# A change to a kernel

A Trainium2 kernel in Tile for eight cores. Each change is traced through the code before it is run; then its result is given, and at the end why.

## The inputs

From the reference program:

~~~python
D_MODEL = 1024
BATCH = 1
SEQ = 512
DEPTH = 1
D_RNN = 1024
RNN_BLOCKS = 4
RNN_BW = D_RNN // RNN_BLOCKS
CONV_W = 4
LRU_C = 8.0
ATT_GROUPS = ((128, 1), (512, 4), (2048, 16))
N_GROUPS = len(ATT_GROUPS)
ATT_HEADS = 8
ATT_HEAD_DIM = 64
ATT_W = ATT_HEADS * ATT_HEAD_DIM
ATT_BLOCK = 128
OFF_XR = 0
OFF_YR = OFF_XR + D_RNN
OFF_Q = OFF_YR + D_RNN
OFF_K = OFF_Q + N_GROUPS * ATT_W
OFF_V = OFF_K + N_GROUPS * ATT_W
OFF_GA = OFF_V + N_GROUPS * ATT_W
OFF_GB = OFF_GA + D_MODEL
N_IN = OFF_GB + D_MODEL
N_EXPERTS = 32
TOP_K = 4
D_FF = D_MODEL
SWIGLU_ALPHA = 1.702
SWIGLU_LIMIT = 7.0
MOE_BLOCK = 128
PLE_DIM = 256
ALPHA = (2.0 * DEPTH) ** 0.25
BETA = (8.0 * DEPTH) ** -0.25
LN_EPS = 1e-5
kernel_name = 'hybrid_rglru_dilated_attn_moe_deepnorm'
_first_inputs = setup_float32
_narrow_inputs = setup_float32
~~~

The reference program's inputs, by name, type and shape, before any split over the cores:

~~~text
x: bfloat16 [1, 512, 1024]
p: bfloat16 [1, 1, 512, 256]
w_in: bfloat16 [1, 1024, 8704]
conv_w: bfloat16 [1, 4, 1024]
conv_b: bfloat16 [1, 1024]
w_rg: bfloat16 [1, 4, 256, 256]
b_rg: bfloat16 [1, 1024]
w_ig: bfloat16 [1, 4, 256, 256]
b_ig: bfloat16 [1, 1024]
lru_lambda: bfloat16 [1, 1024]
w_rnn_out: bfloat16 [1, 1024, 1024]
w_att_out: bfloat16 [1, 512, 1024]
w_out: bfloat16 [1, 1024, 1024]
ln1_g: bfloat16 [1, 1024]
ln1_b: bfloat16 [1, 1024]
w_router: bfloat16 [1, 1024, 32]
b_router: bfloat16 [1, 32]
w_gate: bfloat16 [1, 32, 1024, 1024]
b_gate: bfloat16 [1, 32, 1024]
w_up: bfloat16 [1, 32, 1024, 1024]
b_up: bfloat16 [1, 32, 1024]
w_down: bfloat16 [1, 32, 1024, 1024]
b_down: bfloat16 [1, 32, 1024]
ln2_g: bfloat16 [1, 1024]
ln2_b: bfloat16 [1, 1024]
w_ple: bfloat16 [1, 256, 1024]
w_ple_gate: bfloat16 [1, 1024, 1024]
b_ple_gate: bfloat16 [1, 1024]
ln3_g: bfloat16 [1, 1024]
ln3_b: bfloat16 [1, 1024]
~~~

## The kernel

This version passes the check below.

~~~python
from contextlib import ExitStack
import numpy as np
import ml_dtypes
import concourse.bass as bass
from concourse import mybir
BF = mybir.dt.bfloat16
I32 = mybir.dt.int32
F32 = mybir.dt.float32
ACT = mybir.ActivationFunctionType
ALU = mybir.AluOpType
AX = mybir.AxisListType
ALPHA = 2.0 ** 0.25
EPS = 1e-5
GROUPS = [list(range(8))]
NEG = -1.0e30
OFF_YR, OFF_Q, OFF_K, OFF_V, OFF_GA, OFF_GB = 1024, 2048, 3584, 5120, 6656, 7680
WBUFS = 16
INFLIGHT = 4
NWARM = 10
CAP = 128
ALL = ("core_a", "core_b", "hbm")
def input_shard_spec():
    return {
        "p": (None, None, ALL, None),
        "conv_w": (None, None, ("core_a", "core_b")),
        "conv_b": (None, ("core_a", "core_b")),
        "w_rg": (None, ("core_a", "core_b"), None, "hbm"),
        "w_ig": (None, ("core_a", "core_b"), None, "hbm"),
        "b_rg": (None, ALL),
        "b_ig": (None, ALL),
        "lru_lambda": (None, ALL),
        "w_gate": (None, ALL, None, None),
        "w_up": (None, ALL, None, None),
        "w_down": (None, ALL, None, None),
        "b_gate": (None, ALL, None),
        "b_up": (None, ALL, None),
    }
def _constants():
    i = np.arange(128)
    cols = {}
    cols["ident"] = np.eye(128)
    cols["tri"] = (i[:, None] < i[None, :]).astype(np.float32)
    cols["ones"] = np.ones((128, 128))
    cols["iota"] = np.tile(i[None, :], (128, 1))
    sel = np.zeros((128, 4, 64))
    for b in range(4):
        for a in range(16):
            sel[a::16, b, b * 16 + a] = 1.0
    cols["sel"] = sel.reshape(128, 256)
    cols["pair"] = 0.5 * (i[:, None] % 64 == i[None, :] % 64)
    causal = i[:, None] >= i[None, :]
    cols["m2"] = np.where(causal & ((i[:, None] - i[None, :]) % 4 == 0), 0.0, NEG)
    return cols
def kernel(tc, ins, outs):
    nc = tc.nc
    pid = nc.partition_id()
    cols = _constants()
    offs, pos = {}, 0
    for k_, v_ in cols.items():
        offs[k_] = (pos, v_.shape[1])
        pos += v_.shape[1]
    table = nc.inline_tensor(np.concatenate(list(cols.values()), 1).astype(ml_dtypes.bfloat16))
    with ExitStack() as es:
        cp = es.enter_context(tc.tile_pool(name="cp", bufs=1))
        wp = es.enter_context(tc.tile_pool(name="wp", bufs=WBUFS))
        ex = es.enter_context(tc.tile_pool(name="ex", bufs=1))
        mix = tc.tile_pool(name="mix", bufs=1)
        mx = mix.__enter__()
        ps = tc.tile_pool(name="ps", bufs=4, space=bass.MemoryType.PSUM)
        pp = ps.__enter__()
        def c(name):
            o, n = offs[name]
            return consts[:, o:o + n]
        def f2k(name):
            return mx.tile([128, 512], F32, name=name, tag="f2k", bufs=6)
        def mmt():
            return pp.tile([128, 512], F32, name="mm")
        def tpt():
            return pp.tile([128, 1024], BF, name="tp", tag="mm")
        consts = cp.tile([128, pos], BF, name="consts")
        ident = consts[:, 0:128]
        xs = [mx.tile([128, 1024], BF, name=f"xs{r}", tag="f2k", bufs=6) for r in range(4)]
        x_v = ins["x"][0].rearrange("(i r) d -> i r d", r=4)
        w_in = ins["w_in"][0]
        def load_cols(dst, off, n, eng):
            eng.dma_start(out=dst, in_=w_in[:, bass.ds(off, n)].rearrange("(k p) c -> p k c", p=128))
        vrow = ex.tile([128, 128], BF, name="vrow")
        warm = mx.tile([128, 512], BF, name="warm", tag="f2k", bufs=6)
        nc.vector.memset(warm[:], 0.0)
        vrow2 = mx.tile([128, 128], BF, name="vrow2")
        nc.vector.memset(vrow2[:], 0.0)
        nc.vector.memset(vrow[:], 0.0)
        nc.scalar.dma_start(out=ident, in_=table[:, 0:128])
        for r in range(4):
            nc.sync.dma_start(out=xs[r][:], in_=x_v[:, r, :])
        nc.scalar.copy(warm[0:1, 0:1], warm[0:1, 1:2])
        nc.scalar.dma_start(out=vrow2[0:8, :], in_=ins["conv_w"][0].rearrange("k (h p) -> (k h) p", p=128))
        nc.scalar.dma_start(out=vrow2[8:10, :], in_=ins["conv_b"][:, :].rearrange("o (h p) -> (o h) p", p=128))
        nc.gpsimd.dma_start(out=vrow2[10:11, :], in_=ins["b_rg"][:, :])
        nc.gpsimd.dma_start(out=vrow2[11:12, :], in_=ins["b_ig"][:, :])
        nc.gpsimd.dma_start(out=vrow2[12:13, :], in_=ins["lru_lambda"][:, :])
        wxr = mx.tile([128, 8, 256], BF, name="wxr")
        wq01 = mx.tile([128, 8, 128], BF, name="wq01", tag="wz", bufs=3)
        wk01 = mx.tile([128, 8, 128], BF, name="wk01", tag="wz", bufs=3)
        wyr = mx.tile([128, 8, 128], BF, name="wyr", tag="wz", bufs=3)
        wqk2 = mx.tile([128, 8, 128], BF, name="wqk2")
        wv = mx.tile([128, 8, 192], BF, name="wv")
        wga = mx.tile([128, 8, 128], BF, name="wga")
        wgb = mx.tile([128, 8, 128], BF, name="wgb")
        wrg = mx.tile([128, 2, 128], BF, name="wrg")
        wig = mx.tile([128, 2, 128], BF, name="wig")
        load_cols(wxr, (pid // 2) * 256, 256, nc.sync)
        for g in range(2):
            load_cols(wq01[:, :, g * 64:(g + 1) * 64], OFF_Q + g * 512 + pid * 64, 64, nc.sync)
        for g in range(2):
            load_cols(wk01[:, :, g * 64:(g + 1) * 64], OFF_K + g * 512 + pid * 64, 64, nc.sync)
        load_cols(wqk2[:, :, 0:64], OFF_Q + 2 * 512 + pid * 64, 64, nc.sync)
        load_cols(wqk2[:, :, 64:128], OFF_K + 2 * 512 + pid * 64, 64, nc.sync)
        nc.sync.dma_start(out=consts[:, 128:], in_=table[:, 128:])
        nc.gpsimd.dma_start(out=wrg[:], in_=ins["w_rg"][0, 0].rearrange("(k p) c -> p k c", p=128))
        nc.gpsimd.dma_start(out=wig[:], in_=ins["w_ig"][0, 0].rearrange("(k p) c -> p k c", p=128))
        for g in range(3):
            load_cols(wv[:, :, g * 64:(g + 1) * 64], OFF_V + g * 512 + pid * 64, 64, nc.sync)
        load_cols(wga, OFF_GA + pid * 128, 128, nc.sync)
        load_cols(wyr, OFF_YR + pid * 128, 128, nc.sync)
        load_cols(wgb, OFF_GB + pid * 128, 128, nc.sync)
        nc.gpsimd.dma_start(out=vrow[0:32, :], in_=ins["b_gate"][0].rearrange("e (j p) -> (e j) p", p=128))
        nc.gpsimd.dma_start(out=vrow[32:64, :], in_=ins["b_up"][0].rearrange("e (j p) -> (e j) p", p=128))
        flight = []
        def piece(dst, src):
            d = nc.sync.dma_start(out=dst, in_=src)
            if len(flight) >= INFLIGHT:
                tc.add_manual_dep(d.ins, flight[-INFLIGHT].ins.name,
                                  mybir.DependencyInfo(mybir.DependencyClass.Sync, mybir.DependencyReason.DATA),
                                  reason="bulk loads in flight")
            flight.append(d)
        def half(src, q):
            w = wp.tile([128, 8, 512], BF, name="w")
            v = src[:, q * 512:(q + 1) * 512].rearrange("(k p) n -> p k n", p=128)
            for k in range(0, 8, 2):
                piece(w[:, k:k + 2, :], v[:, k:k + 2, :])
            return w
        def big(src):
            return [half(src, q) for q in range(2)]
        def cols_of(w, k, j):
            return w[j // 4][:, k, (j % 4) * 128:(j % 4 + 1) * 128]
        w_rnn = big(ins["w_rnn_out"][0])
        w_att = wp.tile([128, 4, 1024], BF, name="w")
        for b in range(4):
            piece(w_att[:, b, :], ins["w_att_out"][0].rearrange("(r b a) n -> b r a n", r=8, b=4)[b])
        w_out = big(ins["w_out"][0])
        xr = mx.tile([128, 2, 515], BF, name="xr")
        k0 = mx.tile([128, 512], BF, name="k0")
        k1 = mx.tile([128, 512], BF, name="k1")
        nc.vector.memset(xr[:, :, 0:3], 0.0)
        nc.vector.memset(k0[64:128, :], 0.0)
        nc.vector.memset(k1[0:64, :], 0.0)
        m0 = mx.tile([128, 4, 512], BF, name="m0")
        m1 = mx.tile([128, 128], BF, name="m1")
        nc.gpsimd.memset(m0[:], 0.0)
        nc.gpsimd.memset(m1[:], 0.0)
        fill = nc.gpsimd.to_reg(NEG)
        for r in range(4):
            mv_ = m0[:, r, :].rearrange("p (r j) -> p r j", r=4)
            nc.gpsimd.affine_select(mv_, mv_, [[-1, 4], [-4, 128]], ALU.is_ge, fill, base=r, channel_multiplier=4)
            nc.gpsimd.affine_select(mv_, mv_, [[1, 4], [4, 128]], ALU.is_ge, fill, base=128 - r, channel_multiplier=-4)
        nc.gpsimd.affine_select(m1[:], m1[:], [[-1, 128]], ALU.is_ge, fill, base=0, channel_multiplier=1)
        def own_tokens(dst, src, eng):
            for q in range(2):
                eng.dma_start(out=dst[q * 64:(q + 1) * 64, :], in_=src[:, q * 512:(q + 1) * 512])
        x_own = mx.tile([128, 512], BF, name="x_own")
        own_tokens(x_own, ins["x"][0, bass.ds(pid * 64, 64), :], nc.gpsimd)
        def vec_rows(pool, nm):
            tl = pool.tile([128, 512], BF, name=nm)
            own_tokens(tl, ins[nm][:, :].to_broadcast([64, 1024]), nc.gpsimd)
            return tl
        ln1 = (vec_rows(mx, "ln1_g"), vec_rows(mx, "ln1_b"))
        wr = ex.tile([128, 8, 32], BF, name="wr")
        nc.gpsimd.dma_start(out=wr[:], in_=ins["w_router"][0].rearrange("(k p) e -> p k e", p=128))
        br = ex.tile([1, 32], BF, name="br")
        nc.gpsimd.dma_start(out=br[:], in_=ins["b_router"][:, :])
        mhalf = ex.tile([128, 1], F32, name="mhalf")
        nc.vector.memset(mhalf[:], -0.5)
        quarter = mx.tile([128, 1], F32, name="quarter")
        nc.vector.memset(quarter[:], 0.25)
        ew = [[], [], [], []]
        def load_gate_up(e):
            g_, u_ = ins["w_gate"][0, e], ins["w_up"][0, e]
            g0, u0 = half(g_, 0), half(u_, 0)
            ew[e] += [[g0, half(g_, 1)], [u0, half(u_, 1)]]
        load_gate_up(0)
        load_gate_up(1)
        ew[0].append(big(ins["w_down"][0, 0]))
        vec = mx.tile([128, 13], F32, name="vec")
        sm = mx.tile([128, 8], F32, name="sm")
        diag = mx.tile([128, 8, 128], BF, name="diag")
        xT = mx.tile([128, 8, 512], BF, name="xT")
        xc = mx.tile([128, 2, 512], BF, name="xc")
        qA = mx.tile([128, 512], BF, name="qA")
        qC = mx.tile([64, 512], BF, name="qC")
        k2 = mx.tile([64, 512], BF, name="k2")
        vv = mx.tile([128, 4, 192], BF, name="vv")
        sg = mx.tile([128, 2, 512], BF, name="sg")
        hp = mx.tile([128, 512], BF, name="hp")
        oT = mx.tile([64, 512], BF, name="oT")
        oT_v = oT[:].rearrange("p (i r) -> p r i", r=4)
        def dil(tl, r):
            return tl.rearrange("p (i r) -> p r i", r=4)[:, r, :]
        def zmm(out, wt):
            for k in range(8):
                nc.tensor.matmul(out, lhsT=wt[:, k, :], rhs=xT[:, k, :], start=(k == 0), stop=(k == 7))
        front = tc.manual_schedule(engines={mybir.EngineType.PE, mybir.EngineType.Pool})
        front.__enter__()
        pw = mmt()
        for i in range(NWARM):
            nc.tensor.matmul(pw[:], lhsT=warm[:, 0:128], rhs=warm[:], start=True, stop=True)
        for r in range(4):
            tp = tpt()
            for k in range(8):
                nc.tensor.transpose(tp[:, k * 128:(k + 1) * 128], xs[r][:, k * 128:(k + 1) * 128], ident)
            for h, cp_ in ((0, nc.vector.tensor_copy), (1, nc.scalar.copy)):
                cp_(xT[:, h * 4:(h + 1) * 4, :].rearrange("p k (i r) -> p k r i", r=4)[:, :, r, :],
                    tp[:, h * 512:(h + 1) * 512].rearrange("p (k i) -> p k i", k=4))
        for h in range(2):
            pz = mmt()
            zmm(pz[:], wxr[:, :, h * 128:(h + 1) * 128])
            nc.scalar.copy(xr[:, h, 3:515], pz[:])
        pz = mmt()
        zmm(pz[:], wq01)
        nc.vector.tensor_copy(qA[:], pz[:])
        tp = tpt()
        nc.tensor.transpose(tp[:, 0:128], vrow2[:], ident)
        nc.vector.tensor_copy(vec[:], tp[:, 0:13])
        for q in range(8):
            nc.vector.tensor_scalar(diag[:, q, :], ident, vec[:, q:q + 1], None, ALU.mult)
        pz = mmt()
        zmm(pz[:], wk01)
        nc.vector.tensor_copy(k0[0:64, :], pz[0:64, :])
        nc.vector.tensor_copy(k1[64:128, :], pz[64:128, :])
        for h in range(2):
            pz = mmt()
            for k in range(4):
                nc.tensor.matmul(pz[:], lhsT=diag[:, 2 * k + h, :], rhs=xr[:, h, k:k + 512], start=(k == 0), stop=(k == 3))
            nc.scalar.activation(xc[:, h, :], pz[:], ACT.Identity, bias=vec[:, 8 + h:9 + h])
        lam = vec[:, 12:13]
        nc.scalar.activation(sm[:, 0:1], lam, ACT.Abs)
        nc.scalar.activation(sm[:, 1:2], sm[:, 0:1], ACT.Exp, scale=-1.0)
        nc.scalar.activation(sm[:, 2:3], sm[:, 1:2], ACT.Ln, bias=1.0)
        nc.vector.tensor_scalar(sm[:, 3:4], lam, -1.0, 0.0, ALU.mult, ALU.max)
        nc.vector.tensor_add(sm[:, 4:5], sm[:, 2:3], sm[:, 3:4])
        nc.vector.tensor_scalar(sm[:, 5:6], sm[:, 4:5], -4.0, None, ALU.mult)
        nc.vector.tensor_scalar(sm[:, 6:8], vec[:, 10:12], 0.5, None, ALU.mult)
        pz = mmt()
        zmm(pz[:], wqk2)
        nc.vector.tensor_copy(qC[:], pz[0:64, :])
        nc.vector.tensor_copy(k2[:], pz[64:128, :])
        sc = {}
        def scores(r):
            s = sc[r] = pp.tile([128, 1024], F32, name="s", bufs=2)
            nc.tensor.matmul(s[:, 0:512], lhsT=ident, rhs=m0[:, r, :], start=True, stop=False)
            nc.tensor.matmul(s[:, 0:512], lhsT=dil(qA[:], r), rhs=k0[:].rearrange("p (j r) -> p r j", r=4), start=False, stop=True)
            nc.tensor.matmul(s[:, 512:640], lhsT=ident, rhs=m1[:], start=True, stop=False)
            nc.tensor.matmul(s[:, 512:640], lhsT=dil(qA[:], r), rhs=dil(k1[:], r), start=False, stop=True)
            nc.tensor.matmul(s[:, 640:768], lhsT=ident, rhs=c("m2"), start=True, stop=False)
            nc.tensor.matmul(s[:, 640:768], lhsT=dil(qC[:], r), rhs=dil(k2[:], r), start=False, stop=True)
            st = mx.tile([128, 4], F32, name="st", bufs=2)
            nc.vector.tensor_reduce(st[:, 0:1], s[:, 0:768], AX.X, ALU.max)
            nc.vector.tensor_scalar(st[:, 1:2], st[:, 0:1], -0.125, None, ALU.mult)
            pe = mx.tile([128, 768], BF, name="pe", tag="wz", bufs=3)
            nc.scalar.activation(pe[:], s[:, 0:768], ACT.Exp, bias=st[:, 1:2], scale=0.125, accum_out=st[:, 2:3])
            nc.vector.reciprocal(st[:, 3:4], st[:, 2:3])
            nc.vector.tensor_scalar(pe[:], pe[:], st[:, 3:4], None, ALU.mult)
            sc[r] = pe
        def probs_T(r):
            tp = tpt()
            for j in range(6):
                nc.tensor.transpose(tp[:, j * 128:(j + 1) * 128], sc[r][:, j * 128:(j + 1) * 128], ident)
            pt = mx.tile([128, 768], BF, name="pt", tag="wz", bufs=3)
            nc.scalar.copy(pt[:], tp[:, 0:768])
            sc[r] = pt
        def attend(r):
            po = mmt()
            for j in range(6):
                lv = vv[:, j, 0:64] if j < 4 else vv[:, r, (j - 3) * 64:(j - 2) * 64]
                nc.tensor.matmul(po[0:64, 0:128], lhsT=lv, rhs=sc[r][:, j * 128:(j + 1) * 128], start=(j == 0), stop=(j == 5))
            nc.vector.tensor_copy(oT_v[:, r, :], po[0:64, 0:128])
        def merge_gate(i, w):
            pz = mmt()
            zmm(pz[:], w)
            nc.scalar.activation(sg[:, i, :], pz[:], ACT.Tanh, scale=0.5)
            nc.vector.tensor_scalar(sg[:, i, :], sg[:, i, :], 0.5, 0.5, ALU.mult, ALU.add)
        def heat(t, n):
            for i in range(n):
                nc.tensor.matmul(t[:, 0:512], lhsT=ident, rhs=consts[:, 0:512], start=True, stop=True)
        scores(0)
        th = []
        for i, w in enumerate((wrg, wig)):
            pz = mmt()
            for h in range(2):
                nc.tensor.matmul(pz[:], lhsT=w[:, h, :], rhs=xc[:, h, :], start=(h == 0), stop=(h == 1))
            t_ = f2k(f"th{i}")
            nc.scalar.activation(t_[:], pz[:], ACT.Tanh, bias=sm[:, 6 + i:7 + i], scale=0.5)
            th.append(t_)
        a_t, bx = th
        nc.scalar.activation(a_t[:], a_t[:], ACT.Exp, bias=sm[:, 5:6], scale=sm[:, 5:6])
        a2 = f2k("a2")
        nc.vector.tensor_mul(a2[:], a_t[:], a_t[:])
        nc.scalar.activation(a2[:], a2[:], ACT.Sqrt, bias=quarter[:], scale=-0.25)
        scores(1)
        for h in range(2):
            pz = mmt()
            for r2 in range(2):
                for k in range(8):
                    nc.tensor.matmul(pz[:, r2 * 192:(r2 + 1) * 192], lhsT=dil(xT[:, k, :], 2 * h + r2), rhs=wv[:, k, :],
                                     start=(k == 0), stop=(k == 7))
            nc.scalar.copy(vv[:, 2 * h:2 * h + 2, :].rearrange("p r d -> p (r d)"), pz[:, 0:384])
        nc.vector.scalar_tensor_tensor(bx[:], bx[:], 1.0, xc[:, bass.ds(pid % 2, 1), :].rearrange("p o t -> p (o t)"),
                                       ALU.add, ALU.mult)
        probs_T(0)
        merge_gate(0, wga)
        scores(2)
        attend(0)
        probs_T(1)
        nc.vector.tensor_mul(bx[:], bx[:], a2[:])
        hh = f2k("hh")
        nc.vector.tensor_tensor_scan(hh[:], a_t[:], bx[:], 0.0, ALU.mult, ALU.add)
        pz = mmt()
        zmm(pz[:], wyr)
        yr = f2k("yr")
        y2 = f2k("y2")
        G0 = 0.7978845608028654
        nc.scalar.copy(yr[:], pz[:])
        nc.scalar.activation(y2[:], pz[:], ACT.Square)
        scores(3)
        attend(1)
        probs_T(2)
        nc.vector.tensor_scalar(y2[:], y2[:], 0.044715 * G0, G0, ALU.mult, ALU.add)
        nc.vector.tensor_mul(y2[:], y2[:], yr[:])
        nc.scalar.activation(y2[:], y2[:], ACT.Tanh)
        nc.vector.scalar_tensor_tensor(y2[:], y2[:], 1.0, yr[:], ALU.add, ALU.mult)
        nc.vector.scalar_tensor_tensor(hp[:], y2[:], 0.5, hh[:], ALU.mult, ALU.mult)
        merge_gate(1, wgb)
        attend(2)
        probs_T(3)
        ht = pp.tile([128, 1024], F32, name="s", bufs=2)
        heat(ht, 3)
        attend(3)
        g_all = mx.tile([128, 2, 8, 64], BF, name="g_all")
        h_all = mx.tile([128, 8, 64], BF, name="h_all")
        o_all = mx.tile([128, 4, 64], BF, name="o_all")
        with tc.collective(replica_groups=GROUPS, shared_outs=[g_all[:], h_all[:], o_all[:]], sems=4) as cc:
            a2a = "R p (S t) -> S p R t"
            i2 = cc.remote_dma_broadcast_einops(h_all[:], hp[:], remote_sem=cc.sems[2], rearrange=a2a)
            i0 = cc.remote_dma_broadcast_einops(g_all[:, 0], sg[:, 0, :], remote_sem=cc.sems[0], rearrange=a2a)
            i1 = cc.remote_dma_broadcast_einops(g_all[:, 1], sg[:, 1, :], remote_sem=cc.sems[1], rearrange=a2a)
            i3 = cc.remote_dma_broadcast_einops(o_all[:], oT[:], remote_sem=cc.sems[3],
                                                rearrange="R (b a) (S t) -> S (R a) b t", sizes={"a": 16})
            cc.wait_inc(cc.sems[0], i0, acquire=[g_all[:, 0]])
            cc.wait_inc(cc.sems[1], i1, acquire=[g_all[:, 1]])
            cc.wait_inc(cc.sems[2], i2, acquire=[h_all[:]])
            cc.wait_inc(cc.sems[3], i3, acquire=[o_all[:]])
        ya = mmt()
        for j in range(8):
            for k in range(8):
                nc.tensor.matmul(ya[:, j * 64:(j + 1) * 64], lhsT=cols_of(w_rnn, k, j), rhs=h_all[:, k, :],
                                 start=(k == 0), stop=(k == 7))
        t1 = f2k("t1")
        t2 = f2k("t2")
        nc.vector.tensor_mul(t1[:], ya[:], g_all[:, 0].rearrange("p r t -> p (r t)"))
        heat(ht, 10)
        yb = mmt()
        for j in range(8):
            for k in range(4):
                nc.tensor.matmul(yb[:, j * 64:(j + 1) * 64], lhsT=w_att[:, k, j * 128:(j + 1) * 128], rhs=o_all[:, k, :],
                                 start=(k == 0), stop=(k == 3))
        heat(ht, 5)
        mg = mx.tile([128, 8, 64], BF, name="mg")
        for h in range(2):
            hs = slice(h * 256, (h + 1) * 256)
            nc.vector.tensor_mul(t2[:, hs], yb[:, hs], g_all[:, 1].rearrange("p r t -> p (r t)")[:, hs])
            nc.vector.tensor_add(mg[:].rearrange("p r t -> p (r t)")[:, hs], t1[:, hs], t2[:, hs])
        pair = ex.tile([128, 128], F32, name="pair")
        nc.vector.tensor_copy(pair[:], c("pair"))
        def by_halves(out, lhs_of, w, n=8, first=True):
            for k in range(n):
                for q in range(2):
                    nc.tensor.matmul(out[q * 64:(q + 1) * 64, :], lhsT=lhs_of(k), rhs=w(k, q),
                                     start=(first and k == 0), stop=(k == n - 1))
        def layer_norm(pool, pq, res, gb, outs_):
            bs = ex.tile([128, 6], F32, name="bs", bufs=2)
            nc.vector.bn_stats(bs[:], res[:])
            mv = ex.tile([128, 8], F32, name="mv", bufs=2)
            nc.vector.bn_aggr(mv[:, 0:2], bs[:])
            nc.vector.tensor_scalar(mv[:, 1:2], mv[:, 1:2], EPS, None, ALU.add)
            nc.tensor.matmul(pq[:, 0:2], lhsT=pair[:], rhs=mv[:, 0:2], start=True, stop=True)
            nc.vector.tensor_copy(mv[:, 2:4], pq[:, 0:2])
            nc.vector.tensor_sub(mv[:, 4:5], mv[:, 0:1], mv[:, 2:3])
            nc.vector.scalar_tensor_tensor(mv[:, 5:6], mv[:, 4:5], mv[:, 4:5], mv[:, 3:4], ALU.mult, ALU.add)
            nc.gpsimd.tensor_tensor(mv[:, 6:7], mv[:, 5:6], mhalf[:], ALU.pow)
            nc.vector.scalar_tensor_tensor(res[:], res[:], mv[:, 2:3], gb[0][:], ALU.subtract, ALU.mult)
            for o in outs_:
                nc.vector.scalar_tensor_tensor(o[:], res[:], mv[:, 6:7], gb[1][:], ALU.mult, ALU.add)
        r1 = ex.tile([128, 512], F32, name="res", bufs=2)
        ph = mmt()
        by_halves(ph, lambda k: mg[:, k, :], lambda k, q: w_out[q][:, k, :])
        nc.vector.scalar_tensor_tensor(r1[:], x_own[:], ALPHA, ph[:], ALU.mult, ALU.add)
        x1 = ex.tile([128, 512], F32, name="x1")
        x1h = ex.tile([128, 512], BF, name="x1h")
        layer_norm(pp, mmt(), r1, ln1, [x1h, x1])
        ps.__exit__(None, None, None)
        mix.__exit__(None, None, None)
        mo = es.enter_context(tc.tile_pool(name="mo", bufs=1, reuse_waits="tile"))
        ps2 = tc.tile_pool(name="ps2", bufs=4, space=bass.MemoryType.PSUM, reuse_waits="tile")
        pp = ps2.__enter__()
        banks = [pp.tile([128, 512], F32, name=f"mm{i}", tag=f"mm{i}", bufs=1) for i in range(4)]
        turn = [0]
        def mm2():
            turn[0] += 1
            return banks[turn[0] % 4]
        def tp2():
            return pp.tile([128, 1024], BF, name="tp", bufs=2)
        for z in banks:
            nc.scalar.mul(z[:], consts[:, 0:512], 0.0)
        x_all = mo.tile([128, 8, 512], BF, name="x_all", tag="land")
        x1l = mo.tile([128, 512], BF, name="x1l")
        nc.vector.tensor_sub(x1l[:], x1[:], x1h[:])
        G = mo.tile([64, 32], BF, name="G")
        G_all = mo.tile([128, 4, 32], BF, name="G_all")
        ccx = tc.collective(replica_groups=GROUPS, shared_outs=[x_all[:], G_all[:]], sems=2)
        cc = ccx.__enter__()
        ix = cc.remote_dma_broadcast_einops(x_all[:], x1h[:], remote_sem=cc.sems[0],
                                            repeat="R (c a) f -> S (R a) c f", sizes={"a": 16})
        xhT = mo.tile([128, 2, 512], BF, name="xhT")
        for i, xx in enumerate((x1h, x1l)):
            tp = tp2()
            for j in range(4):
                nc.tensor.transpose(tp[:, j * 128:(j + 1) * 128], xx[:, j * 128:(j + 1) * 128], ident)
            (nc.vector.tensor_copy if i else nc.scalar.copy)(xhT[:, i, :], tp[:, 0:512])
        pl = mm2()
        nc.tensor.matmul(pl[0:64, 0:32], lhsT=c("ones")[0:1, 0:64], rhs=br[:], start=True, stop=False)
        for i in range(2):
            for j in range(4):
                for q in range(2):
                    nc.tensor.matmul(pl[0:64, 0:32], lhsT=xhT[:, i, j * 128 + q * 64:j * 128 + (q + 1) * 64],
                                     rhs=wr[:, q * 4 + j, :], start=False, stop=(i == 1 and j == 3 and q == 1))
        lg = mo.tile([64, 32], F32, name="lg")
        nc.vector.tensor_copy(lg[:], pl[0:64, 0:32])
        top = mo.tile([64, 8], F32, name="top")
        nc.vector.max(top[:], lg[:])
        msk = mo.tile([64, 32], F32, name="msk")
        nc.vector.tensor_scalar(msk[:], lg[:], top[:, 3:4], None, ALU.is_ge)
        rs = mo.tile([64, 4], F32, name="rs")
        nc.vector.tensor_scalar(rs[:, 0:1], top[:, 0:1], -1.0, None, ALU.mult)
        nc.scalar.activation(lg[:], lg[:], ACT.Exp, bias=rs[:, 0:1])
        nc.vector.tensor_mul(lg[:], lg[:], msk[:])
        nc.vector.tensor_reduce(rs[:, 1:2], lg[:], AX.X, ALU.add)
        nc.vector.reciprocal(rs[:, 2:3], rs[:, 1:2])
        g_made = nc.vector.tensor_scalar(G[:], lg[:], rs[:, 2:3], None, ALU.mult)
        ig = cc.remote_dma_broadcast_einops(G_all[:], G[:], remote_sem=cc.sems[1],
                                            repeat="R (b a) f -> S (R a) b f", sizes={"a": 16})
        at = len(flight)
        load_gate_up(2)
        tc.add_manual_dep(flight[at].ins, g_made.ins.name,
                          mybir.DependencyInfo(mybir.DependencyClass.Sync, mybir.DependencyReason.DATA),
                          reason="gates first")
        ew[1].append(big(ins["w_down"][0, 1]))
        load_gate_up(3)
        ew[2].append(big(ins["w_down"][0, 2]))
        ew[3].append(big(ins["w_down"][0, 3]))
        wple = wp.tile([128, 2, 1024], BF, name="w")
        piece(wple[:], ins["w_ple"][0].rearrange("(k p) n -> p k n", p=128))
        wpg = big(ins["w_ple_gate"][0])
        ln2 = (vec_rows(mo, "ln2_g"), vec_rows(mo, "ln2_b"))
        ln3 = (vec_rows(mo, "ln3_g"), vec_rows(mo, "ln3_b"))
        bd = mo.tile([32, 1024], BF, name="bd")
        nc.gpsimd.dma_start(out=bd[:], in_=ins["b_down"][0])
        bpg = mo.tile([1, 1024], BF, name="bpg")
        nc.gpsimd.dma_start(out=bpg[:], in_=ins["b_ple_gate"][:, :])
        p_own = mo.tile([64, 256], BF, name="p_own")
        nc.gpsimd.dma_start(out=p_own[:], in_=ins["p"][0, 0])
        cc.wait_inc(cc.sems[0], ix, acquire=[x_all[:]])
        cc.wait_inc(cc.sems[1], ig, acquire=[G_all[:]])
        ccx.__exit__(None, None, None)
        GT = mo.tile([32, 64], BF, name="GT")
        tp = tp2()
        nc.tensor.transpose(tp[0:32, 0:64], G[:], ident[0:64, 0:64])
        nc.vector.tensor_copy(GT[:], tp[0:32, 0:64])
        ht = pp.tile([128, 512], F32, name="py", bufs=2)
        heat(ht, 9)
        Gl = mo.tile([128, 4, 4], F32, name="Gl")
        nc.vector.tensor_copy(Gl[:], G_all[:, :, bass.ds(pid * 4, 4)])
        mk = mo.tile([128, 4, 4], BF, name="mk")
        nc.vector.tensor_scalar(mk[:], Gl[:], 0.0, None, ALU.is_gt)
        pc = mm2()
        for b in range(4):
            for b2 in range(b):
                nc.tensor.matmul(pc[:, b * 4:(b + 1) * 4], lhsT=c("ones"), rhs=mk[:, b2, :], start=(b2 == 0), stop=False)
            nc.tensor.matmul(pc[:, b * 4:(b + 1) * 4], lhsT=c("tri"), rhs=mk[:, b, :], start=(b == 0), stop=True)
        for b in range(4):
            nc.tensor.matmul(pc[:, 16:20], lhsT=c("ones"), rhs=mk[:, b, :], start=(b == 0), stop=(b == 3))
        tg = mo.tile([128, 4, 4], F32, name="tg")
        nc.vector.scalar_tensor_tensor(tg[:].rearrange("p b e -> p (b e)"), pc[:, 0:16], 1.0,
                                       mk[:].rearrange("p b e -> p (b e)"), ALU.add, ALU.mult)
        nc.vector.tensor_scalar(tg[:], tg[:], -1.0, None, ALU.add)
        cnt = mo.tile([1, 4], I32, name="cnt")
        nc.vector.tensor_scalar(cnt[:], pc[0:1, 16:20], 1.0, float(CAP), ALU.max, ALU.min)
        full = mo.tile([1, 6], I32, name="full")
        nc.vector.tensor_copy(full[:, 0:4], pc[0:1, 16:20])
        nc.vector.tensor_reduce(full[:, 4:5], pc[0:1, 16:20], AX.X, ALU.max)
        iota = c("iota")
        tgo = mo.tile([128, 4], F32, name="tgo")
        Gh = mo.tile([128, 4, 4], F32, name="Gh")
        nc.vector.tensor_scalar(Gh[:], Gl[:], 0.5, None, ALU.mult)
        def dyn_mm(e, out, lhsT, rhs, start, stop, wide=0):
            srs, move = width[e]
            m = nc.tensor.matmul(out.shape_from_register(srs[0]), lhsT=lhsT, rhs=rhs.shape_from_register(srs[wide]),
                                 start=start, stop=stop)
            tc.add_manual_dep(m.ins, move.ins.name,
                              mybir.DependencyInfo(mybir.DependencyClass.NoSync, mybir.DependencyReason.SCHED_ONLY),
                              reason="shape register")
        def static_mm(e, out, lhsT, rhs, start, stop):
            nc.tensor.matmul(out, lhsT=lhsT, rhs=rhs, start=start, stop=stop)
        def slots(e):
            s0 = mo.tile([128, 4, 128], BF, name="Sel", bufs=2)
            s1 = mo.tile([128, 4, 128], BF, name="SelG", bufs=2)
            if CAP < 128:
                nc.vector.memset(s0[:], 0.0)
                nc.vector.memset(s1[:], 0.0)
            for b in range(4):
                nc.vector.tensor_scalar(s0[:, b, 0:CAP], iota[:, 0:CAP], tg[:, b, e:e + 1], None, ALU.is_equal)
            for b in range(4):
                nc.vector.tensor_scalar(s1[:, b, 0:CAP], iota[:, 0:CAP], tg[:, b, e:e + 1], Gh[:, b, e:e + 1], ALU.is_equal, ALU.mult)
            return s0, s1
        def gather(e, s0, mm_):
            xg = mo.tile([128, 8, 128], BF, name="xg", bufs=2)
            for q in range(2):
                pg = mm2()
                for k4 in range(4):
                    for b in range(4):
                        mm_(e, pg[:, k4 * 128:(k4 + 1) * 128], x_all[:, q * 4 + b, k4 * 128:(k4 + 1) * 128], s0[:, b, :],
                            b == 0, b == 3)
                (nc.vector.tensor_copy if q else nc.scalar.copy)(xg[:, q * 4:(q + 1) * 4, :].rearrange("p k s -> p (k s)"), pg[:])
            return xg
        def swiglu(pg, pu, hT, q):
            gb = mo.tile([128, 512], BF, name="gb", bufs=2)
            ub = mo.tile([128, 512], BF, name="ub", bufs=2)
            tt = mo.tile([128, 512], BF, name="tt", bufs=2)
            nc.vector.tensor_scalar(gb[:], pg[:], 7.0, None, ALU.min)
            nc.scalar.activation(tt[:], gb[:], ACT.Tanh, scale=0.851)
            nc.vector.tensor_scalar(ub[:], pu[:], -7.0, 7.0, ALU.max, ALU.min)
            nc.vector.scalar_tensor_tensor(tt[:], tt[:], 1.0, gb[:], ALU.add, ALU.mult)
            nc.vector.scalar_tensor_tensor(hT[:, q * 4:(q + 1) * 4, :].rearrange("p j s -> p (j s)"), ub[:], 1.0, tt[:],
                                           ALU.add, ALU.mult)
        def gate_up(e, xg):
            hT = mo.tile([128, 8, 128], BF, name="hT", bufs=2)
            for q in range(2):
                pg, pu = mm2(), mm2()
                for (pt_, w, vo) in ((pg, ew[e][0][q], 0), (pu, ew[e][1][q], 32)):
                    for j4 in range(4):
                        j = q * 4 + j4
                        js = slice(j4 * 128, (j4 + 1) * 128)
                        for k in range(8):
                            dyn_mm(e, pt_[:, js], w[:, k, js], xg[:, k, :], k == 0, False)
                        r = vo + e * 8 + j
                        dyn_mm(e, pt_[:, js], vrow[:], ident[:, r:r + 1].to_broadcast([128, 128]), False, True, wide=1)
                swiglu(pg, pu, hT, q)
            return hT
        def down(e, hT):
            ys = mo.tile([128, 1024], BF, name="ys", bufs=3)
            for q in range(2):
                down_half(ew[e][2], hT, ys, q)
            return ys
        def down_half(wd, hT, ys, q):
            py = pp.tile([128, 512], F32, name="py", bufs=2)
            for j in range(8):
                nc.tensor.matmul(py[:], lhsT=hT[:, j, :], rhs=wd[q][:, j, :], start=(j == 0), stop=(j == 7))
            (nc.vector.tensor_copy if q else nc.scalar.copy)(ys[:, q * 512:(q + 1) * 512], py[:])
        def gates_T(s1):
            g = mo.tile([128, 4, 128], BF, name="GTe", bufs=4)
            tp = tp2()
            for b in range(4):
                nc.tensor.transpose(tp[:, b * 128:(b + 1) * 128], s1[:, b, :], ident)
            nc.vector.tensor_copy(g[:].rearrange("p b t -> p (b t)"), tp[:, 0:512])
            return g
        part = mo.tile([128, 4, 1024], BF, name="part")
        s0, s1 = slots(0)
        xg = gather(0, s0, static_mm)
        width = []
        for e in range(4):
            n = nc.tensor.value_load(cnt[0:1, e:e + 1], min_val=1, max_val=CAP)
            srs = [nc.tensor.shape_register(2 * e + i) for i in range(2)]
            width.append((srs, nc.tensor.move_shape(srs, [[(1, n)], [(0, n)]])))
        fullest = nc.values_load(full[0:1, 4:5], min_val=0, max_val=512)
        ys, GTe, hT = [], [], []
        def overflow(e, blk):
            f_hT, f_ys, f_gt = hT[2], ys[1], GTe[0]
            wg, wu, wd = ew[3][0], ew[3][1], ew[2][2]
            nc.vector.tensor_scalar(tgo[:], tg[:, :, e], float(-CAP * blk), None, ALU.add)
            for b in range(4):
                nc.vector.tensor_scalar(s0[:, b, 0:CAP], iota[:, 0:CAP], tgo[:, b:b + 1], None, ALU.is_equal)
                nc.vector.tensor_scalar(s1[:, b, 0:CAP], iota[:, 0:CAP], tgo[:, b:b + 1], Gh[:, b, e:e + 1], ALU.is_equal, ALU.mult)
            for q in range(2):
                pg = mm2()
                for k4 in range(4):
                    for b in range(4):
                        nc.tensor.matmul(pg[:, k4 * 128:(k4 + 1) * 128], lhsT=x_all[:, q * 4 + b, k4 * 128:(k4 + 1) * 128],
                                         rhs=s0[:, b, :], start=(b == 0), stop=(b == 3))
                nc.scalar.copy(xg[:, q * 4:(q + 1) * 4, :].rearrange("p k s -> p (k s)"), pg[:])
            for q in range(2):
                pg, pu = mm2(), mm2()
                for pt_, w, vo in ((pg, wg[q], 0), (pu, wu[q], 32)):
                    for j4 in range(4):
                        js = slice(j4 * 128, (j4 + 1) * 128)
                        r = vo + e * 8 + q * 4 + j4
                        for k in range(8):
                            nc.tensor.matmul(pt_[:, js], lhsT=w[:, k, js], rhs=xg[:, k, :], start=(k == 0), stop=False)
                        nc.tensor.matmul(pt_[:, js], lhsT=vrow[:], rhs=ident[:, r:r + 1].to_broadcast([128, 128]),
                                         start=False, stop=True)
                swiglu(pg, pu, f_hT, q)
            for b in range(4):
                tp = tp2()
                nc.tensor.transpose(tp[:, 0:128], s1[:, b, :], ident)
                nc.vector.tensor_copy(f_gt[:, b, :], tp[:, 0:128])
            for q in range(2):
                down_half(wd, f_hT, f_ys, q)
                for b in range(4):
                    po = mm2()
                    nc.tensor.matmul(po[:], lhsT=f_gt[:, b, :], rhs=f_ys[:, q * 512:(q + 1) * 512], start=True, stop=True)
                    sl = slice(q * 512, (q + 1) * 512)
                    nc.vector.tensor_add(part[:, b, sl], po[:], part[:, b, sl])
        def overflow_all():
            counts = [nc.values_load(full[0:1, e:e + 1], min_val=0, max_val=512) for e in range(4)]
            for e in range(4):
                with tc.If(counts[e] > CAP):
                    for w, src in ((ew[3][0], "w_gate"), (ew[3][1], "w_up"), (ew[2][2], "w_down")):
                        for q in range(2):
                            v = ins[src][0, e][:, q * 512:(q + 1) * 512].rearrange("(k p) n -> p k n", p=128)
                            nc.sync.dma_start(out=w[q][:], in_=v)
                    overflow(e, 1)
                    for blk in range(2, -(-512 // CAP)):
                        with tc.If(counts[e] > CAP * blk):
                            overflow(e, blk)
        def combine_first():
            for q in range(2):
                for b in range(4):
                    po = mm2()
                    for i in range(3):
                        nc.tensor.matmul(po[:], lhsT=GTe[i][:, b, :], rhs=ys[i][:, q * 512:(q + 1) * 512],
                                         start=(i == 0), stop=(i == 2))
                    (nc.vector.tensor_copy if b % 2 else nc.scalar.copy)(part[:, b, q * 512:(q + 1) * 512], po[:])
        for e in range(4):
            hT.append(gate_up(e, xg))
            GTe.append(gates_T(s1))
            if e < 3:
                s0, s1 = slots(e + 1)
                xg = gather(e + 1, s0, dyn_mm)
            if e > 0:
                ys.append(down(e - 1, hT[e - 1]))
        pT = mo.tile([128, 2, 64], BF, name="pT")
        tp = tp2()
        for k in range(2):
            nc.tensor.transpose(tp[:, k * 64:(k + 1) * 64], p_own[:, k * 128:(k + 1) * 128], ident[0:64, 0:64])
        nc.vector.tensor_copy(pT[:].rearrange("p k t -> p (k t)"), tp[:, 0:128])
        y3 = mo.tile([128, 1024], BF, name="ys", bufs=3)
        down_half(ew[3][2], hT[3], y3, 0)
        combine_first()
        with tc.If(fullest > CAP):
            overflow_all()
        p_all = mo.tile([128, 4, 1024], BF, name="p_all", tag="land")
        with tc.collective(replica_groups=GROUPS, shared_outs=[p_all[:]], sems=2) as cc:
            incs = []
            for q in range(2):
                sl = slice(q * 512, (q + 1) * 512)
                if q:
                    down_half(ew[3][2], hT[3], y3, 1)
                for b in range(4):
                    po = mm2()
                    nc.tensor.matmul(po[:], lhsT=GTe[3][:, b, :], rhs=y3[:, sl], start=True, stop=(b % 2 == 1))
                    if b % 2:
                        nc.vector.tensor_add(part[:, b, sl], po[:], part[:, b, sl])
                    else:
                        nc.tensor.matmul(po[:], lhsT=ident, rhs=part[:, b, sl], start=False, stop=True)
                        nc.scalar.copy(part[:, b, sl], po[:])
                incs.append(cc.remote_dma_broadcast_einops(p_all[:, :, sl], part[:, :, sl], remote_sem=cc.sems[q],
                                                           rearrange="R (S a) b f -> S (R a) b f"))
            for q in range(2):
                cc.wait_inc(cc.sems[q], incs[q], acquire=[p_all[:, :, q * 512:(q + 1) * 512]])
        ple = mo.tile([128, 512], F32, name="ple")
        pq = mm2()
        by_halves(pq, lambda k: pT[:, k, :], lambda k, q: wple[:, k, q * 512:(q + 1) * 512], n=2)
        nc.vector.tensor_scalar(ple[:], pq[:], 0.5, None, ALU.mult)
        r2 = ex.tile([128, 512], F32, name="res", bufs=2)
        ph = mm2()
        for q in range(2):
            nc.tensor.matmul(ph[q * 64:(q + 1) * 64, :], lhsT=GT[:], rhs=bd[:, q * 512:(q + 1) * 512], start=True, stop=False)
        for q in range(2):
            for b in range(4):
                nc.tensor.matmul(ph[q * 64:(q + 1) * 64, :], lhsT=c("sel")[:, b * 64:(b + 1) * 64],
                                 rhs=p_all[:, b, q * 512:(q + 1) * 512], start=False, stop=(b == 3))
        nc.vector.scalar_tensor_tensor(r2[:], x1[:], ALPHA, ph[:], ALU.mult, ALU.add)
        x2 = mo.tile([128, 512], F32, name="x2")
        x2h = mo.tile([128, 512], BF, name="x2h")
        layer_norm(pp, mm2(), r2, ln2, [x2h, x2])
        x2T = mo.tile([128, 4, 128], BF, name="x2T")
        tp = tp2()
        for j in range(4):
            nc.tensor.transpose(tp[:, j * 128:(j + 1) * 128], x2h[:, j * 128:(j + 1) * 128], ident)
        nc.vector.tensor_copy(x2T[:].rearrange("p k t -> p (k t)"), tp[:, 0:512])
        r3 = ex.tile([128, 512], F32, name="res", bufs=2)
        ph = mm2()
        for q in range(2):
            nc.tensor.matmul(ph[q * 64:(q + 1) * 64, :], lhsT=c("ones")[0:1, 0:64], rhs=bpg[:, q * 512:(q + 1) * 512],
                             start=True, stop=False)
        by_halves(ph, lambda k: x2T[:, k % 4, (k // 4) * 64:(k // 4 + 1) * 64], lambda k, q: wpg[q][:, k, :], first=False)
        tt = mo.tile([128, 512], F32, name="tg3")
        nc.scalar.activation(tt[:], ph[:], ACT.Tanh, scale=0.5)
        nc.vector.scalar_tensor_tensor(tt[:], tt[:], 1.0, ple[:], ALU.add, ALU.mult)
        nc.vector.scalar_tensor_tensor(r3[:], x2[:], ALPHA, tt[:], ALU.mult, ALU.add)
        xo = mo.tile([128, 512], BF, name="xo")
        layer_norm(pp, mm2(), r3, ln3, [xo])
        every = mo.tile([128, 8, 512], BF, name="every", tag="land")
        with tc.collective(replica_groups=GROUPS, shared_outs=[every[:]], sems=1) as cc:
            inc = cc.remote_dma_broadcast_einops(every[:], xo[:], remote_sem=cc.sems[0],
                                                 repeat="R (c a) f -> S (R a) c f", sizes={"a": 16})
            cc.wait_inc(cc.sems[0], inc, acquire=[every[:]])
        o_v = outs[0][0].rearrange("(r b a) d -> b r a d", r=8, b=4)
        for b in range(4):
            for q in range(2):
                (nc.sync if b % 2 else nc.scalar).dma_start(out=o_v[b][:, :, q * 512:(q + 1) * 512], in_=every[:, q * 4 + b, :])
        front.__exit__(None, None, None)
        ps2.__exit__(None, None, None)
~~~

## The check

Each version is built for the chip and then run in the instruction-level simulator with its race detector on. The run must end, and the outputs must be finite and agree with the reference within bounds. A version can fail by a data race, a semaphore race, a deadlock, NaN or inf, wrong values, a read of memory that it has not written, or a refusal by the build. The simulator fills memory that was never written with NaN and refuses most reads of bytes that still belong to an earlier tile. Tile gives a tile its slot at its first write; tiles of one tag take their slots in the order in which the code first writes them, while other ready work may be reordered; a deadlock over slots is found when the kernel is built. The race detector takes semaphore waits and drains, with what follows from them, as order. Queue order serves between TensorE's matmuls and transposes, except in the row-tile case below; on another engine it does not order a compute instruction's write after an earlier compute instruction's read, whatever the distance. It also counts as data races, when nothing orders them, two engines on one PSUM bank and 32-partition quadrant, reads included; two matmuls from different row tiles of one tiling mode into one bank and quadrant; and two Pool instructions in which different Q7 cores both read or both write the same 16 partitions, the cores being counted from each operand's start partition. A wait on an engine's compute instruction covers its earlier compute instructions. Most reads of SBUF or PSUM bytes last written under another tensor's name are refused, padding included.

## Change 1, to the kernel above

~~~diff
--- before.py
+++ after.py
@@ -506,7 +506,6 @@
         nc.vector.tensor_scalar(cnt[:], pc[0:1, 16:20], 1.0, float(CAP), ALU.max, ALU.min)
         full = mo.tile([1, 6], I32, name="full")
         nc.vector.tensor_copy(full[:, 0:4], pc[0:1, 16:20])
-        nc.vector.tensor_reduce(full[:, 4:5], pc[0:1, 16:20], AX.X, ALU.max)
         iota = c("iota")
         tgo = mo.tile([128, 4], F32, name="tgo")
         Gh = mo.tile([128, 4, 4], F32, name="Gh")
@@ -590,9 +589,15 @@
             n = nc.tensor.value_load(cnt[0:1, e:e + 1], min_val=1, max_val=CAP)
             srs = [nc.tensor.shape_register(2 * e + i) for i in range(2)]
             width.append((srs, nc.tensor.move_shape(srs, [[(1, n)], [(0, n)]])))
+        mka = mo.tile([128, 4, 32], BF, name="mka")
+        nc.vector.tensor_scalar(mka[:], G_all[:], 0.0, None, ALU.is_gt)
+        pa = mm2()
+        for b in range(4):
+            nc.tensor.matmul(pa[:, 0:32], lhsT=c("ones"), rhs=mka[:, b, :], start=(b == 0), stop=(b == 3))
+        nc.vector.tensor_reduce(full[:, 4:5], pa[0:1, 0:32], AX.X, ALU.max)
         fullest = nc.values_load(full[0:1, 4:5], min_val=0, max_val=512)
         ys, GTe, hT = [], [], []
-        def overflow(e, blk):
+        def overflow(e, blk, ov):
             f_hT, f_ys, f_gt = hT[2], ys[1], GTe[0]
             wg, wu, wd = ew[3][0], ew[3][1], ew[2][2]
             nc.vector.tensor_scalar(tgo[:], tg[:, :, e], float(-CAP * blk), None, ALU.add)
@@ -627,19 +632,30 @@
                     po = mm2()
                     nc.tensor.matmul(po[:], lhsT=f_gt[:, b, :], rhs=f_ys[:, q * 512:(q + 1) * 512], start=True, stop=True)
                     sl = slice(q * 512, (q + 1) * 512)
-                    nc.vector.tensor_add(part[:, b, sl], po[:], part[:, b, sl])
+                    nc.vector.tensor_add(ov[:, b, sl], po[:], ov[:, b, sl])
         def overflow_all():
             counts = [nc.values_load(full[0:1, e:e + 1], min_val=0, max_val=512) for e in range(4)]
+            ov, got = (t[:].rearrange("p k n -> p (k n)").rearrange("p (b n) -> p b n", b=4) for t in ew[3][2])
+            nc.vector.memset(ov, 0.0)
             for e in range(4):
                 with tc.If(counts[e] > CAP):
                     for w, src in ((ew[3][0], "w_gate"), (ew[3][1], "w_up"), (ew[2][2], "w_down")):
                         for q in range(2):
                             v = ins[src][0, e][:, q * 512:(q + 1) * 512].rearrange("(k p) n -> p k n", p=128)
                             nc.sync.dma_start(out=w[q][:], in_=v)
-                    overflow(e, 1)
+                    overflow(e, 1, ov)
                     for blk in range(2, -(-512 // CAP)):
                         with tc.If(counts[e] > CAP * blk):
-                            overflow(e, blk)
+                            overflow(e, blk, ov)
+            with tc.collective(replica_groups=GROUPS, shared_outs=[got], sems=1) as cc:
+                inc = cc.remote_dma_broadcast_einops(got, ov, remote_sem=cc.sems[0], rearrange="R (S a) b f -> S (R a) b f")
+                cc.wait_inc(cc.sems[0], inc, acquire=[got])
+            po = mm2()
+            for q in range(2):
+                for b in range(4):
+                    nc.tensor.matmul(po[q * 64:(q + 1) * 64, :], lhsT=c("sel")[:, b * 64:(b + 1) * 64],
+                                     rhs=got[:, b, q * 512:(q + 1) * 512], start=(b == 0), stop=(b == 3))
+            nc.vector.scalar_tensor_tensor(x1[:], po[:], 1.0 / ALPHA, x1[:], ALU.mult, ALU.add)
         def combine_first():
             for q in range(2):
                 for b in range(4):
@@ -661,12 +677,14 @@
         for k in range(2):
             nc.tensor.transpose(tp[:, k * 64:(k + 1) * 64], p_own[:, k * 128:(k + 1) * 128], ident[0:64, 0:64])
         nc.vector.tensor_copy(pT[:].rearrange("p k t -> p (k t)"), tp[:, 0:128])
+        front.__exit__(None, None, None)
+        front = tc.manual_schedule(engines={mybir.EngineType.PE, mybir.EngineType.Pool, mybir.EngineType.Activation,
+                                            mybir.EngineType.DVE})
+        front.__enter__()
         y3 = mo.tile([128, 1024], BF, name="ys", bufs=3)
         down_half(ew[3][2], hT[3], y3, 0)
         combine_first()
-        with tc.If(fullest > CAP):
-            overflow_all()
-        p_all = mo.tile([128, 4, 1024], BF, name="p_all", tag="land")
+        p_all = wp.tile([128, 4, 1024], BF, name="w")
         with tc.collective(replica_groups=GROUPS, shared_outs=[p_all[:]], sems=2) as cc:
             incs = []
             for q in range(2):
@@ -689,6 +707,8 @@
         pq = mm2()
         by_halves(pq, lambda k: pT[:, k, :], lambda k, q: wple[:, k, q * 512:(q + 1) * 512], n=2)
         nc.vector.tensor_scalar(ple[:], pq[:], 0.5, None, ALU.mult)
+        with tc.If(fullest > CAP):
+            overflow_all()
         r2 = ex.tile([128, 512], F32, name="res", bufs=2)
         ph = mm2()
         for q in range(2):
~~~

### Trace

1. Hunks in order.
 (a) The DVE reduce of `pc[0:1, 16:20]` into `full[:, 4:5]` goes away.
 (b) New tile `mka` (tag `mka`, 256 B per partition), a new `mm2()` bank `pa`, four PE matmuls, and a DVE reduce of `pa[0:1, 0:32]` into `full[:, 4:5]`.
 (c) `overflow` takes `ov` and adds into it instead of `part`.
 (d) `overflow_all` views the two `ew[3][2]` tiles as `ov` and `got`, clears `ov`, runs a one-semaphore collective, four `sel` matmuls per half into one bank, and a DVE update of `x1`.
 (e) The manual schedule is closed and reopened with Activation and DVE added, just before `y3`.
 (f) The `If` leaves this place. `p_all` moves from `mo` tag `land` to `wp` tag `w`.
 (g) The `If` returns after `ple`.

2. Hunks (a) and (b): is `full[:, 4:5]` written before its load? The new reduce precedes `fullest = nc.values_load(full[0:1, 4:5], ...)`. Its input `pa[0:1, 0:32]` is covered by matmuls with `start=(b == 0)` over columns 0 to 31. `mka` is `[128, 4, 32]` from `G_all`, also `[128, 4, 32]`, so every read byte has a writer. The reduce has one PSUM input and an SBUF output, legal for the Vector engine. All cores hold the same `G_all`, so `fullest` is the same on all eight, and a collective under the `If` meets eight equal decisions. Closed.

3. The extra `mm2()` shifts the bank rotation by one. `dyn_mm` writes only n columns per block and `swiglu` reads all 512, so stale columns are read. The loop `nc.scalar.mul(z[:], consts[:, 0:512], 0.0)` wrote every bank once, and all later contents are finite under the same tensor names. Slots at or beyond n have zero columns in `SelG`. Closed.

4. Space, in bytes per partition.
 - `wp`: 16 × 8192 = 131072.
 - `cp`: 2048.
 - `ex`: 256+512+64+32+512+64+64+4096+2048+1024 = 8672.
 - `mo` before the change: land 8192, part 8192, ys 6144, gb/ub/tt 6144, Sel and SelG 4096, xg 4096, hT 4096, GTe 4096, ln2 and ln3 4096, bd and bpg 4096, xhT, ple, x2 and tg3 8192, x1l, x2h, x2T and xo 4096, and small tiles 1856, which is 67392.

 The sum is 209184. With `mka` it is 209440, under the about 208 KiB that the Trainium skill gives as usable in "SBUF — State Buffer". It fits by about 3400 B.

5. Does `p_all` find a slot in tag `w`? Tiles in order: 5 for `w_rnn`, `w_att` and `w_out`; 4+4+2 for the first loads; 4+2+4+2+2 after the gates; 1 for `wple`; 2 for `wpg`. That makes 32, so `p_all` is the 33rd. Still live then: `ew[3][0]`, `ew[3][1]`, `ew[2][2]` and `ew[3][2]` at two each, `wple` and `wpg`, which is 11 of 16. Expert 2's gate and up tiles are already consumed, and 4×1024 bf16 is 8192 B, the tag's size. A slot exists. `x_all` keeps `land` until `every`, so the moved overflow still gathers from its own bytes.

6. Hunk (e), the tag `ys` with `bufs=3`. Its tiles are ys0 from `down(0, ...)` at e=1, ys1 at e=2, ys2 at e=3, and then `y3 = mo.tile([128, 1024], BF, name="ys", bufs=3)`, the fourth. The question is when a slot frees for `y3`. Its first write is in `down_half(ew[3][2], hT[3], y3, 0)`: with q=0 the evacuation is `nc.scalar.copy` into `ys[:, 0:512]`, on ACT. The readers of ys0, ys1 and ys2 are in `combine_first()`, which stands after that line: `rhs=ys[i][:, q * 512:(q + 1) * 512]` for i = 0..2, q = 0 and 1. ys1 is also `f_ys` in `overflow`, later still. So the earliest a slot can free is after the last matmuls of `combine_first` (q=1, b=3), which read ys0 and ys2.

7. Can those matmuls be reached before the `y3` copy? PE is in written order: the eight `py` matmuls of `y3`, then the combine matmuls. `py` has its own two banks, so PE passes on. First four trips, q=0, b=0..3: `mm2()` gives four different banks, call them B0 to B3. Evacuation is ACT for b=0 and b=2, DVE for b=1 and b=3, from `(nc.vector.tensor_copy if b % 2 else nc.scalar.copy)`. The fifth trip, q=1, b=0, takes B0 again and must wait until the ACT copy of q=0, b=0 has read B0.

8. Where is that ACT copy? Before the change, `front` held only PE and Pool, so ACT could run ready combine copies ahead of the blocked `y3` copy. The new `front` names `mybir.EngineType.Activation` too, and it is entered before `y3`. ACT's written order is then: copy `py` into `y3` (waits for a `ys` slot), copy B0 into `part`, copy B2, and so on. The `y3` copy is at the head.

9. Closing the cycle: the ACT `y3` copy waits for the release of ys0 or ys2; that release waits for the PE matmul of q=1, b=3; PE is held at q=1, b=0 waiting for B0; B0 waits for the ACT copy that stands behind the `y3` copy. Nothing outside the ring breaks it: four banks carry only four of the eight trips, and ys1 is released even later. The printed lines do not define `manual_schedule`; its name and the PE and Pool use support keeping written order on the listed engines. Under that reading the ring exists on every schedule.

10. Remaining places, briefly. `ov` and `got` flatten 8×512 to 4×1024, and `ew[3][2]` was last read by `down_half(..., y3, 1)`, before the moved `If`. `nc.vector.tensor_add(ov..., po[:], ov...)` has one PSUM input. The `po` halves start at partitions 0 and 64 with disjoint outputs, each group opened by `start=(b == 0)`; "PSUM — Partial Sum Buffer" calls groups in different quadrants of one bank independent. `x1` gains po/ALPHA, and `r2` multiplies by ALPHA, so the sum is right. `x1` is written in the `If` before `r2` reads it.

11. Weighing. The gate move, the bank rotation, the space, the `p_all` slot and the overflow sums hold on the lines shown. The slot ring over `ys` is met when the schedule is built, before any simulated instruction, and is certain if ACT keeps written order. The forecast is a deadlock over slots found by the build; the residual doubt lies in how strictly the manual schedule binds ACT.

Verdict before the run: it deadlocks (chance of passing: 8 in 100).

### Result

The version deadlocked.

~~~text
concourse.bass_interp.DeadlockException: Deadlock detected!
Tile ys_2030 (needed by I-2040, InstTensorCopy from kernel.py::576) is waiting for a slot of tag 'ys' (without tag= or offset=, a tile's tag is its name) of pool 'mo' (bufs=3); all of that tag's slots are held by ys_1578, ys_1812, ys_2001.
If the tiles on a line above must be live at the same time, raise bufs= for their tag or give some of them another tag.
Core 0, ins I-2044, InstTensorCopy from kernel.py::666 deadlocked waiting for instruction I-2040, InstTensorCopy from kernel.py::576 to start in instruction I-2044
Core 0, ins I-2052, InstTensorCopy from kernel.py::666 deadlocked waiting for instruction I-2044, InstTensorCopy from kernel.py::666 to start in instruction I-2052
Core 0, ins I-2057, InstMatmult from kernel.py::664 deadlocked waiting for instruction I-2044, InstTensorCopy from kernel.py::666 to complete in instruction I-2057
Core 0, ins I-2058, InstMatmult from kernel.py::664 deadlocked waiting for instruction I-2057, InstMatmult from kernel.py::664 to start in instruction I-2058
Core 0, ins I-2059, InstMatmult from kernel.py::664 deadlocked waiting for instruction I-2058, InstMatmult from kernel.py::664 to start in instruction I-2059
Core 0, ins I-2060, InstTensorCopy from kernel.py::666 deadlocked waiting for instruction I-2059, InstMatmult from kernel.py::664 to complete in instruction I-2060
Core 0, ins I-2060, InstTensorCopy from kernel.py::666 deadlocked waiting for instruction I-2052, InstTensorCopy from kernel.py::666 to start in instruction I-2060
Core 0, ins I-2063, InstMatmult from kernel.py::664 deadlocked waiting for instruction I-2062, Ins
~~~

## Trying a fix

Steps 6 to 9 found this ring. The message names `ys_2030`, waited for by I-2040 (line 576), the ACT copy into `y3`; I-2044 (line 666) queues behind it, matmul I-2057 (line 664) needs I-2044. `combine_first()` has to run first, which costs no bytes, unlike a fourth slot.

~~~diff
--- before.py
+++ after.py
@@ -683,6 +683,6 @@
         front.__enter__()
         y3 = mo.tile([128, 1024], BF, name="ys", bufs=3)
+        combine_first()
         down_half(ew[3][2], hT[3], y3, 0)
-        combine_first()
         p_all = wp.tile([128, 4, 1024], BF, name="w")
         with tc.collective(replica_groups=GROUPS, shared_outs=[p_all[:]], sems=2) as cc:
~~~

`combine_first()` needs only the three written `ys` tiles, `GTe` and four banks whose copies now head the ACT and DVE orders. Its last matmuls free ys0 and ys2, and `y3` takes one while ys1 stays for `overflow`. Space stays at 209440 bytes. The doubt is what the deadlock hid: `p_all` as 33rd tile of tag `w`, and the collective inside the `If`, with views of weight tiles as its buffers. Chance of passing: 70 in 100.

The patched version passed the check.

The run confirms that with `combine_first()` first the ring is gone, for the check (not run on a chip), and that nothing behind it fails in the check; no printed line shows whether the overflow arm was taken there. The patch cures the fault. It changes only the written order: the combine matmuls no longer follow the first half of `y3`, they precede it. "has to run first" is too strong: a fourth slot's 2048 B also fit in the about 3400 spare. No other printed place needs mending.

## Why change 1 failed

A tile whose tag is full waits until the last accessor, reader or writer, of one of the tiles holding a slot has run, so on an engine held to written order its first write may not stand ahead of an instruction of that engine that every such release needs. That comes from Tile's slot allocation and from the message, which shows ACT held to written order.

Before the change `front` named only PE and Pool, so ACT could run the combine copies ahead of the waiting `y3` copy, with the same `bufs=3`.

On a chip. The build stops while the instructions are being ordered, so no program exists and nothing reaches a chip.

The trace in hindsight. The forecast was right, by the real cause. Steps 6 to 9 decided it. Recounted: 32 earlier `w` tiles with 11 live, 209184 + 256 = 209440 bytes, about 3400 spare, the fifth trip on the first bank.

Step 9 rested on a reading of `manual_schedule`, which the printed lines do not define. The message settles it, since one ACT copy waits for an earlier one to start. The moved `p_all` and the overflow collective were not reached in the failing run; they stand unchanged in the patched version, which passed, though no run tested either alone.

To carry over. When a change adds an engine to a manual schedule, list the tiles whose first write is on that engine and find the readers that free their slots. If every one of those releases needs, directly or through a chain such as reused PSUM banks, an instruction written later on the same engine, break the ring: for example, write the readers and what they need first, or give the tag one more buffer where space allows.
